# Row-wise loading and reduction of the first adaLN modulation, with the attention steps split into smaller stages on a new tick table

A Trainium2 kernel in Tile, reviewed for correctness before it was run.

## The reference

~~~python
import math
import jax, jax.numpy as jnp
from jax import lax
import numpy as np
D_MODEL = 1024
BATCH = 1
SEQ = 256
DEPTH = 1
HEAD_DIM = 64
SB_HEADS = 8
MB_HEADS = 8
SB_WIDTH = SB_HEADS * HEAD_DIM
MB_WIDTH = MB_HEADS * HEAD_DIM
SB_QBLOCK = 128
MB_BLOCK = 256
MB_TOPK = 3
MB_QCHUNK = 64
REL_BUCKETS = 32
REL_MAX_DIST = 128
IN_WIDTH = 3 * SB_WIDTH + 3 * MB_WIDTH + 2 * D_MODEL
N_EXPERTS = 64
N_GROUPS = 8
TOPK_GROUPS = 4
TOPK_EXPERTS = 8
EXPERT_FF = 256
SHARED_FF = 256
ROUTED_SCALE = 2.5
MOE_ROW_BLOCK = 256
N_MOD = 6
EPS = 1e-6
NEG = -1e30
kernel_name = "hybrid_stickbreak_moba_moe_adaln"
def rms_norm(x, g):
    x32 = x.astype(jnp.float32)
    y = x32 * lax.rsqrt(jnp.mean(x32 * x32, axis=-1, keepdims=True) + EPS)
    return (y * g.astype(jnp.float32)).astype(x.dtype)
def modulate(h, shift, scale):
    return h * (1.0 + scale[:, None, :]) + shift[:, None, :]
def split_heads(t, n_heads):
    b, s, _ = t.shape
    return t.reshape(b, s, n_heads, HEAD_DIM).transpose(0, 2, 1, 3)
def merge_heads(t):
    b, h, s, d = t.shape
    return t.transpose(0, 2, 1, 3).reshape(b, s, h * d)
def t5_bucket(dist):
    n = jnp.maximum(dist, 0)
    max_exact = REL_BUCKETS // 2
    nf = jnp.maximum(n, 1).astype(jnp.float32)
    large = max_exact + (jnp.log(nf / max_exact) / math.log(REL_MAX_DIST / max_exact)
                         * (REL_BUCKETS - max_exact)).astype(jnp.int32)
    large = jnp.minimum(large, REL_BUCKETS - 1)
    return jnp.where(n < max_exact, n, large)
def stick_breaking_attention(q, k, v):
    s_len = q.shape[2]
    scale = HEAD_DIM ** -0.5
    outs = []
    for i in range(s_len // SB_QBLOCK):
        q0 = i * SB_QBLOCK
        kend = q0 + SB_QBLOCK
        qb = q[:, :, q0:kend]
        kb = k[:, :, :kend]
        vb = v[:, :, :kend]
        z = jnp.einsum('bhqd,bhkd->bhqk', qb, kb).astype(jnp.float32) * scale
        qpos = q0 + jnp.arange(SB_QBLOCK)
        kpos = jnp.arange(kend)
        past = kpos[None, :] < qpos[:, None]
        log_beta = jax.nn.log_sigmoid(z)
        log_rest = jnp.where(past, jax.nn.log_sigmoid(-z), 0.0)
        log_skip = lax.cumsum(log_rest, axis=3, reverse=True) - log_rest
        a = jnp.where(past, jnp.exp(log_beta + log_skip), 0.0)
        outs.append(jnp.einsum('bhqk,bhkd->bhqd', a.astype(v.dtype), vb))
    return jnp.concatenate(outs, axis=2)
def moba_attention(q, k, v, rel_bias):
    b, h, s_len, dh = q.shape
    nb = -(-s_len // MB_BLOCK)
    sp = nb * MB_BLOCK
    pad = ((0, 0), (0, 0), (0, sp - s_len), (0, 0))
    kp = jnp.pad(k, pad)
    vp = jnp.pad(v, pad)
    kblk = kp.reshape(b, h, nb, MB_BLOCK, dh)
    vblk = vp.reshape(b, h, nb, MB_BLOCK, dh)
    kbar = jnp.mean(kblk.astype(jnp.float32), axis=3)
    topk = min(MB_TOPK, nb)
    scale = dh ** -0.5
    bi = jnp.arange(b)[:, None, None, None]
    hi = jnp.arange(h)[None, :, None, None]
    hi5 = hi[..., None]
    offs = jnp.arange(MB_BLOCK)
    def chunk(ci):
        q0 = ci * MB_QCHUNK
        qc = lax.dynamic_slice_in_dim(q, q0, MB_QCHUNK, axis=2)
        qpos = q0 + jnp.arange(MB_QCHUNK)
        blk = q0 // MB_BLOCK
        gate = jnp.einsum('bhqd,bhnd->bhqn', qc.astype(jnp.float32), kbar)
        gate = jnp.where(jnp.arange(nb) < blk, gate, NEG)
        _, sel = lax.top_k(gate, topk)
        valid = sel < blk
        ksel = kblk[bi, hi, sel]
        vsel = vblk[bi, hi, sel]
        kpos_sel = sel[..., None] * MB_BLOCK + offs
        bias_sel = rel_bias[hi5, t5_bucket(qpos[:, None, None] - kpos_sel)]
        s_sel = jnp.einsum('bhqd,bhqjnd->bhqjn', qc, ksel).astype(jnp.float32) * scale + bias_sel
        s_sel = jnp.where(valid[..., None], s_sel, NEG).reshape(b, h, MB_QCHUNK, topk * MB_BLOCK)
        k_own = lax.dynamic_slice_in_dim(kp, blk * MB_BLOCK, MB_BLOCK, axis=2)
        v_own = lax.dynamic_slice_in_dim(vp, blk * MB_BLOCK, MB_BLOCK, axis=2)
        dist = qpos[:, None] - (blk * MB_BLOCK + offs)[None, :]
        s_own = jnp.einsum('bhqd,bhnd->bhqn', qc, k_own).astype(jnp.float32) * scale
        s_own = jnp.where(dist >= 0, s_own + rel_bias[:, t5_bucket(dist)], NEG)
        p = jax.nn.softmax(jnp.concatenate([s_sel, s_own], axis=-1), axis=-1)
        p_sel = p[..., :topk * MB_BLOCK].reshape(b, h, MB_QCHUNK, topk, MB_BLOCK)
        p_own = p[..., topk * MB_BLOCK:]
        return (jnp.einsum('bhqjn,bhqjnd->bhqd', p_sel.astype(v.dtype), vsel)
                + jnp.einsum('bhqn,bhnd->bhqd', p_own.astype(v.dtype), v_own))
    outs = lax.map(chunk, jnp.arange(s_len // MB_QCHUNK))
    return outs.transpose(1, 2, 0, 3, 4).reshape(b, h, s_len, dh)
def swiglu(x, w_gate, w_up, w_down):
    return (jax.nn.silu(x @ w_gate) * (x @ w_up)) @ w_down
def moe_ffn(xt, w_router, router_bias, w_gate_e, w_up_e, w_down_e, w_gate_sh, w_up_sh, w_down_sh):
    t = xt.shape[0]
    scores = jax.nn.sigmoid((xt @ w_router).astype(jnp.float32))
    choice = scores + router_bias.astype(jnp.float32)
    grp = choice.reshape(t, N_GROUPS, N_EXPERTS // N_GROUPS)
    grp_score = jnp.sum(lax.top_k(grp, 2)[0], axis=-1)
    _, gidx = lax.top_k(grp_score, TOPK_GROUPS)
    gmask = jnp.any(gidx[..., None] == jnp.arange(N_GROUPS), axis=1)
    emask = jnp.repeat(gmask, N_EXPERTS // N_GROUPS, axis=1)
    _, eidx = lax.top_k(jnp.where(emask, choice, NEG), TOPK_EXPERTS)
    wts = jnp.take_along_axis(scores, eidx, axis=1)
    wts = wts / jnp.sum(wts, axis=-1, keepdims=True) * ROUTED_SCALE
    n_assign = t * TOPK_EXPERTS
    e_flat = eidx.reshape(n_assign)
    tok_flat = jnp.repeat(jnp.arange(t, dtype=jnp.int32), TOPK_EXPERTS)
    w_flat = wts.reshape(n_assign)
    order = jnp.argsort(e_flat)
    e_s = e_flat[order]
    counts = jnp.bincount(e_flat, length=N_EXPERTS)
    start = jnp.cumsum(counts) - counts
    pcounts = (counts + MOE_ROW_BLOCK - 1) // MOE_ROW_BLOCK * MOE_ROW_BLOCK
    pend = jnp.cumsum(pcounts)
    pstart = pend - pcounts
    dest = pstart[e_s] + (jnp.arange(n_assign) - start[e_s])
    n_blk = -(-n_assign // MOE_ROW_BLOCK) + N_EXPERTS
    n_rows = n_blk * MOE_ROW_BLOCK
    tok_buf = jnp.zeros((n_rows,), jnp.int32).at[dest].set(tok_flat[order])
    w_buf = jnp.zeros((n_rows,), jnp.float32).at[dest].set(w_flat[order])
    blk_expert = jnp.minimum(
        jnp.searchsorted(pend, jnp.arange(n_blk) * MOE_ROW_BLOCK, side='right'), N_EXPERTS - 1)
    def body(acc, bidx):
        rows = lax.dynamic_slice_in_dim(tok_buf, bidx * MOE_ROW_BLOCK, MOE_ROW_BLOCK)
        wr = lax.dynamic_slice_in_dim(w_buf, bidx * MOE_ROW_BLOCK, MOE_ROW_BLOCK)
        e = blk_expert[bidx]
        ye = swiglu(xt[rows], w_gate_e[e], w_up_e[e], w_down_e[e]) * wr[:, None]
        return acc.at[rows].add(ye.astype(acc.dtype)), None
    routed, _ = lax.scan(body, jnp.zeros_like(xt), jnp.arange(n_blk))
    return routed + swiglu(xt, w_gate_sh, w_up_sh, w_down_sh)
def setup_inputs(seed: int = 0) -> dict:
    key = jax.random.key(seed)
    ks = jax.random.split(key, 24)
    f32 = jnp.float32
    L, D, E = DEPTH, D_MODEL, N_EXPERTS
    def nrm(k, shape, s):
        return jax.random.normal(k, shape, f32) * s
    return {
        "x": nrm(ks[0], (BATCH, SEQ, D), 1.0),
        "c": nrm(ks[1], (BATCH, D), 1.0),
        "norm1_g": 1.0 + nrm(ks[2], (L, D), 0.05),
        "norm2_g": 1.0 + nrm(ks[3], (L, D), 0.05),
        "w_ada": nrm(ks[4], (L, D, N_MOD * D), 0.5 * D ** -0.5),
        "b_ada": nrm(ks[5], (L, N_MOD * D), 0.02),
        "w_in": nrm(ks[6], (L, D, IN_WIDTH), D ** -0.5),
        "w_branch_sb": nrm(ks[7], (L, SB_WIDTH, D), SB_WIDTH ** -0.5),
        "w_branch_mb": nrm(ks[8], (L, MB_WIDTH, D), MB_WIDTH ** -0.5),
        "w_out": nrm(ks[9], (L, D, D), D ** -0.5),
        "w_router": nrm(ks[10], (L, D, E), D ** -0.5),
        "router_bias": nrm(ks[11], (L, E), 0.01),
        "w_gate_e": nrm(ks[12], (L, E, D, EXPERT_FF), D ** -0.5),
        "w_up_e": nrm(ks[13], (L, E, D, EXPERT_FF), D ** -0.5),
        "w_down_e": nrm(ks[14], (L, E, EXPERT_FF, D), EXPERT_FF ** -0.5),
        "w_gate_sh": nrm(ks[15], (L, D, SHARED_FF), D ** -0.5),
        "w_up_sh": nrm(ks[16], (L, D, SHARED_FF), D ** -0.5),
        "w_down_sh": nrm(ks[17], (L, SHARED_FF, D), SHARED_FF ** -0.5),
        "rel_bias": nrm(ks[18], (MB_HEADS, REL_BUCKETS), 0.5),
        "final_g": 1.0 + nrm(ks[19], (D,), 0.05),
    }
def reference(x, c, norm1_g, norm2_g, w_ada, b_ada, w_in, w_branch_sb, w_branch_mb, w_out,
              w_router, router_bias, w_gate_e, w_up_e, w_down_e, w_gate_sh, w_up_sh, w_down_sh,
              rel_bias, final_g):
    b, s, d = x.shape
    cuts = [SB_WIDTH, 2 * SB_WIDTH, 3 * SB_WIDTH,
            3 * SB_WIDTH + MB_WIDTH, 3 * SB_WIDTH + 2 * MB_WIDTH, 3 * SB_WIDTH + 3 * MB_WIDTH,
            3 * SB_WIDTH + 3 * MB_WIDTH + D_MODEL]
    for l in range(DEPTH):
        mod = jax.nn.silu(c) @ w_ada[l] + b_ada[l]
        shift1, scale1, gate1, shift2, scale2, gate2 = jnp.split(mod, N_MOD, axis=-1)
        h = modulate(rms_norm(x, norm1_g[l]), shift1, scale1)
        proj = h @ w_in[l]
        q_sb, k_sb, v_sb, q_mb, k_mb, v_mb, g_sb, g_mb = jnp.split(proj, cuts, axis=-1)
        o_sb = stick_breaking_attention(split_heads(q_sb, SB_HEADS), split_heads(k_sb, SB_HEADS),
                                        split_heads(v_sb, SB_HEADS))
        o_mb = moba_attention(split_heads(q_mb, MB_HEADS), split_heads(k_mb, MB_HEADS),
                              split_heads(v_mb, MB_HEADS), rel_bias)
        merged = (jax.nn.sigmoid(g_sb) * (merge_heads(o_sb) @ w_branch_sb[l])
                  + jax.nn.sigmoid(g_mb) * (merge_heads(o_mb) @ w_branch_mb[l]))
        x = x + gate1[:, None, :] * (merged @ w_out[l])
        h2 = modulate(rms_norm(x, norm2_g[l]), shift2, scale2)
        y = moe_ffn(h2.reshape(b * s, d), w_router[l], router_bias[l], w_gate_e[l], w_up_e[l],
                    w_down_e[l], w_gate_sh[l], w_up_sh[l], w_down_sh[l]).reshape(b, s, d)
        x = x + gate2[:, None, :] * y
    return rms_norm(x, final_g)
_drawn_inputs = setup_inputs
def setup_inputs(seed=0):
    import zlib
    import numpy as np
    out = dict(_drawn_inputs(seed))
    spreads = {}
    factors = {'norm1_g': 3.45}
    for name, (base, spread) in spreads.items():
        noise = np.random.default_rng([zlib.crc32(name.encode()), seed]).standard_normal(out[name].shape)
        drawn = base * np.exp(spread * noise) if base else spread * noise
        out[name] = __import__('jax').numpy.asarray(drawn.astype(out[name].dtype))
    for name, factor in factors.items():
        out[name] = (out[name] * factor).astype(out[name].dtype)
    return out
~~~

## The kernel before

This version passed the check below.

Parts that the change does not touch are left out, as marked.

~~~python
import math
from contextlib import ExitStack
import numpy as np
import concourse.bass as bass
import concourse.tile as tile
from concourse import mybir
from concourse._compat import with_exitstack
F32 = mybir.dt.float32
F32R = mybir.dt.float32r
BF = mybir.dt.bfloat16
I32 = mybir.dt.int32
U32 = mybir.dt.uint32
AF = mybir.ActivationFunctionType
OP = mybir.AluOpType
AX = mybir.AxisListType
PSUM = bass.MemoryType.PSUM
DRAM = bass.MemoryType.DRAM
D = 1024
NT = 2
NH = 8
DH = 64
NE = 64
FF = 256
EPS = 1e-6
NEG = -1e30
BUCKETS = 32
MAX_DIST = 128
RING = 7
LOOK = 7
SB_AT = ((8, 11, 13), (10, 12, 17), (14, 16, 21), (18, 20, 23))
MB_AT = ((22, 25, 27), (24, 27, 29), (28, 30, 33), (30, 33, 35))
BIAS_AT = (19, 19, 23, 25)
ROW_AT = tuple((3 + 4 * i, 3 + 4 * i, 3 + 4 * i, 5 + 4 * i) for i in range(8))
QK_AFTER = {0: (1, 1), 1: (2, 2), 3: (1, 1), 4: (2, 2)}
VALUES_AT = 10
SH_AT = 8
NFIX = 6
N128 = 4
N64 = 26
TILES = [(64, i) for i in range(0, NFIX, 2)]
_s = [(128, NFIX + i) for i in range(N128)]
_p = [(64, NFIX + N128 + i) for i in range(0, N64, 2)]
_q = [(32, NFIX + N128 + N64 + i) for i in range(0, NE - NFIX - N128 - N64, 4)]
_last = [_q.pop()]
while _s or _q:
    if _q:
        TILES.append(_q.pop(0))
    if _s:
        TILES.append(_s.pop(0))
TILES += _p + _last
CAP = [0] * NE
# ... lines 52 to 55 left out
C_ID, C_IOTA, C_PIO, C_KEY, C_END = 0, 128, 257, 264, 460
M_TRI, M_ONE, M_MASK, M_UST, M_END = 0, 128, 256, 640, 768
def shape_constants():
# ... lines 59 to 61 left out
    a[:, C_IOTA:C_IOTA + 129] = np.arange(129)
    for i, m in enumerate((32, 64, 128)):
        a[:, C_PIO + i] = p % m + 1
    e = np.arange(NE)
# ... lines 66 to 90 left out
def block_kernel(ctx: ExitStack, tc: tile.TileContext, x, c, norm1_g, norm2_g, w_ada, b_ada, w_in,
# ... lines 92 to 94 left out
    P = 128
    mm = nc.tensor.matmul
    EN = mybir.EngineType
    consts = ctx.enter_context(tc.tile_pool(name="consts", bufs=1))
    dram = ctx.enter_context(tc.tile_pool(name="dram", bufs=1, space=DRAM))
    wk = ctx.enter_context(tc.tile_pool(name="wk", bufs=1))
    ring = ["w8"] * RING
    SIZES = {"w8": RING, "whi": 2, "wlo": 2}
    def k8(tag, shape, dtype=F32):
        return wk.tile(shape, dtype, name=tag, tag=tag, bufs=SIZES.get(tag, 1))
    def w8():
        ring.append(ring.pop(0))
        return k8(ring[-1], [P, 2048])
    def join(*tags):
        ring[:0] = tags
    def small(parts=P, width=512, dtype=F32):
        return wk.tile([parts, width], dtype, name="mg", tag="mg", bufs=4)
    cT = consts.tile([P, 8], F32, name="cT")
    nc.scalar.dma_start(cT, c[0].rearrange("(p j) -> p j", j=8))
    ca = consts.tile([P, C_END], F32, name="ca")
    xs = k8("xs", [P, NT, D])
    wr = consts.tile([P, 8, NE], F32, name="wr")
    biasr = consts.tile([P, NE], F32, name="biasr")
    ident = ca[:, C_ID:C_ID + P]
    iota, iota1 = ca[:, C_IOTA:C_IOTA + P], ca[:, C_IOTA + 1:C_IOTA + 1 + P]
    slot_no = {m: ca[:, C_PIO + i:C_PIO + i + 1] for i, m in enumerate((32, 64, 128))}
    identb = consts.tile([P, P], BF, name="identb")
    ustb = consts.tile([P, P], BF, name="ustb")
    onesb = consts.tile([P, P], BF, name="onesb")
    epst = consts.tile([P, 1], F32, name="epst")
    nc.gpsimd.memset(epst, EPS)
    sr = k8("sr", [P, 2, D])
    g2r = k8("g2r", [P, 2, D])
    G2, shift2 = g2r[:, 0], g2r[:, 1]
    gate2 = consts.tile([P, D], F32, name="gate2")
    ss2 = consts.tile([P, 10], F32, name="ss2")
    def load_gu(wg, wu, h):
        w = w8().rearrange("p (g j f) -> p g j f", g=2, j=4)
        nc.sync.dma_start(w[:, 0], wg.rearrange("(p j) f -> p j f", j=8)[:, 4 * h:4 * h + 4])
        nc.sync.dma_start(w[:, 1], wu.rearrange("(p j) f -> p j f", j=8)[:, 4 * h:4 * h + 4])
        return [w[:, :, j, :] for j in range(4)]
    def load_dn(wd):
        w = w8().rearrange("p (j n) -> p j n", j=2)
        nc.sync.dma_start(w, wd.rearrange("(p j) n -> p j n", j=2))
        return w
    h2, h2v, hp3, r1 = [], [], [], []
    pc = ctx.enter_context(ExitStack())
    pc.enter_context(tc.manual_schedule(engines={EN.PE, EN.Activation, EN.DVE}))
    with ExitStack() as pa:
        ps = pa.enter_context(tc.tile_pool(name="ps", bufs=2, reuse_waits="tile", space=PSUM))
        def big():
            return ps.tile([P, 512], F32, name="big", tag="big", bufs=4)
        def att():
            return ps.tile([P, 512], F32, name="att", tag="att", bufs=4)
        views = {"ada": w_ada[0].rearrange("(p j) n -> p j n", j=8),
                 "in": w_in[0].rearrange("(j p) n -> p j n", p=P),
                 "sb": w_branch_sb[0].rearrange("(j p) n -> p j n", p=P),
                 "mb": w_branch_mb[0].rearrange("(j p) n -> p j n", p=P),
                 "out": w_out[0].rearrange("(j p) n -> p j n", p=P)}
        loaded, pair = {}, [None]
        def load(key):
            if key[0] == "x":
                nc.sync.dma_start(xs, x[0].rearrange("(t p) d -> p t d", p=P))
                return
            if key[0] == "ca":
                nc.sync.dma_start(ca, const_a)
                return
            if key[0] == "g2":
                nc.sync.dma_start(G2, norm2_g[0:1].to_broadcast([P, D]))
                return
            if key[0] == "cm":
                nc.sync.dma_start(cm, const_m)
                return
            if key[0] == "adaj":
                w = loaded[key] = w8().rearrange("p (g j n) -> p g j n", g=2, j=8)
                for g, n in enumerate((1, 0)):
                    o = D * n + 128 * key[1]
                    nc.sync.dma_start(w[:, g], views["ada"][:, :, o:o + 128])
                return
            if key[0] == "inj":
                if key[1] % 2 == 0:
                    pair[0] = w8().rearrange("p (j n) -> p j n", j=2)
                w = loaded[key] = pair[0][:, key[1] % 2]
                nc.sync.dma_start(w, views["in"][:, key[1], 0:1024])
                return
            name, n, h = key
            w = loaded[key] = w8()
            nc.sync.dma_start(w.rearrange("p (j n) -> p j n", j=4),
                              views[name][:, h:h + 4, 512 * n:512 * n + 512])
        split = {}
        def split4(key):
            w, hi, lo = loaded.pop(key), k8("whi", [P, 2048], F32R), k8("wlo", [P, 2048], F32R)
            nc.scalar.activation(hi, w, AF.Copy)
            nc.vector.tensor_tensor(lo, w, hi.bitcast(F32), op=OP.subtract)
            split[key] = [(hi[:, 512 * j:512 * j + 512], lo[:, 512 * j:512 * j + 512]) for j in range(4)]
        def split_late(key):
            tags = [["qksb1", "qksb2", "qksb3", "ada"], ["qkmb0", "qkmb1", "qkmb2", "qkmb3"]]
            hi, lo = ([wk.tile([P, 512], F32R, name="late", tag=t, bufs=2 if t == "ada" else 1) for t in a] for a in tags)
            w = loaded.pop(key)
            for j in range(4):
                wj = w[:, 512 * j:512 * j + 512]
                nc.scalar.activation(hi[j], wj, AF.Copy)
                nc.vector.tensor_tensor(lo[j], wj, hi[j].bitcast(F32), op=OP.subtract)
            split[key] = list(zip(hi, lo))
        def mm3(p, aa, ww, start, stop):
            n = len(aa)
            for i in range(n):
                mm(p, aa[i][0], ww[i][0], start=start and i == 0, stop=False)
                mm(p, aa[i][1], ww[i][0], start=False, stop=False)
            for i in range(n):
                mm(p, aa[i][0], ww[i][1], start=False, stop=stop and i == n - 1)
        gate1 = sr[:, 1]
        cm = k8("cm", [P, M_END])
        ones = cm[:, M_ONE:M_ONE + P]
        sbmask = cm[:, M_MASK:M_MASK + 384]
        gb = consts.tile([P, 24], F32, name="gb")
        biasq = consts.tile([P, 8, 2], F32, name="biasq")
        modq = consts.tile([P, 8, 3], F32, name="modq")
        trir = k8("or", [P, 2, P], F32R)
        onesr = trir[:, 1]
        cpad = consts.tile([P, 8, 32], F32, name="cpad")
        nc.gpsimd.memset(cpad, 0.0)
        rows24 = wk.tile([24, P], F32, name="rows24", tag="zs", bufs=4)
        hh = k8("hh", [P, 8, 256], F32R)
        hl = k8("hl", [P, 8, 256], F32R)
        qkv, oT = {}, {}
        vv = k8("vv", [P, 2, NT, 512])
        for i, name in enumerate(("sb", "mb")):
            qk = [k8(f"qk{name}{hp}", [P, 2, 256]) for hp in range(4)]
            qkv[name] = ([a[:, 0] for a in qk], [a[:, 1] for a in qk], vv[:, i])
            oT[name] = {}
        graw = {}
        acc = {}
        def begin():
            nc.scalar.preload_act_table_set("silu_and_others")
            nc.gpsimd.dma_start(rows24[0:8], norm1_g[0].rearrange("(j p) -> j p", p=P))
            nc.gpsimd.dma_start(rows24[8:24], b_ada[0, 0:2 * D].rearrange("(j p) -> j p", p=P))
            nc.scalar.activation(cpad[:, :, 0], cT, AF.Silu)
            nc.scalar.preload_act_table_set("sqrt_and_others")
        def late_consts():
            nc.gpsimd.tensor_copy(identb, ident)
            nc.gpsimd.tensor_copy(ustb, cm[:, M_UST:M_UST + P])
            nc.gpsimd.tensor_copy(onesb, ones)
            nc.vector.memset(wr[:, 0, 0:1], 0.0)
            nc.vector.memset(biasr[:, 0:1], 0.0)
            nc.gpsimd.dma_start(wr, w_router[0].rearrange("(j p) e -> p j e", j=8))
            nc.gpsimd.dma_start(biasr, router_bias[0:1].to_broadcast([P, NE]))
            nc.scalar.activation(trir, cm[:, M_TRI:M_TRI + 2 * P].rearrange("p (i q) -> p i q", i=2), AF.Copy)
        xn, scr = ([a[:, t] for t in range(NT)] for a in (k8("gr0", [P, NT, D]), k8("gr1", [P, NT, D])))
        def norm1():
            ss = consts.tile([P, 6], F32, name="ss")
            nc.scalar.activation(scr[0], xs[:, 0], AF.Square, accum_out=ss[:, 0:1])
            nc.vector.scalar_tensor_tensor(scr[1], xs[:, 1], 1.0, xs[:, 1], op0=OP.mult, op1=OP.mult,
                                           accum_out=ss[:, 1:2])
            nc.scalar.activation(ss[:, 2:4], ss[:, 0:2], AF.Sqrt, scale=1.0 / D, bias=epst)
            nc.scalar.preload_act_table_set("natural_log_exp_and_others")
            nc.vector.reciprocal(ss[:, 4:6], ss[:, 2:4])
            for t in range(NT):
                nc.vector.tensor_scalar(xn[t], xs[:, t], ss[:, 4 + t:5 + t], None, op0=OP.mult)
        def columns():
            p = att()
            nc.tensor.transpose(p[:, 0:24], rows24, ident[0:24, 0:24])
            nc.vector.tensor_copy(gb, p[:, 0:24])
            nc.vector.tensor_scalar(biasq[:, :, 0], gb[:, 16:24], 1.0, None, op0=OP.add)
            nc.vector.tensor_copy(biasq[:, :, 1], gb[:, 8:16])
        xT, ada_p = {}, {}
        def ada(j):
            p = att()
            w = loaded.pop(("adaj", j))
            for g in range(2):
                for k in range(8):
                    i = 32 * (k % 4)
                    mm(p[i:i + 32, 128 * g:128 * g + 128], cpad[:, k, :], w[:, g, k, :], start=k < 4, stop=k >= 4,
                       skip_group_check=True)
            sb = ada_p[j] = wk.tile([P, 256], F32, name="adasb", tag="ada", bufs=2)
            nc.scalar.activation(sb, p[:, 0:256], AF.Copy)
        def turned(j):
            p = xT[j] = att()
            for t in range(NT):
                nc.tensor.transpose(p[:, t * 128:t * 128 + 128], xn[t][:, j * 128:(j + 1) * 128], ident)
        def modulated(j):
            sb, pt = ada_p.pop(j), att()
            for g in range(2):
                nc.tensor.transpose(pt[:, g * 128:(g + 1) * 128], sb[:, g * 128:(g + 1) * 128], ident)
            m = modq[:, j]
            nc.vector.tensor_reduce(m[:, 0:2], pt[:, 0:256].rearrange("p (g q r) -> p g q r", q=4, r=32)[:, :, :, 0],
                                    axis=AX.X, op=OP.add)
            nc.vector.tensor_tensor(m[:, 0:2], m[:, 0:2], biasq[:, j], op=OP.add)
            nc.vector.tensor_tensor(m[:, 2:3], m[:, 0:1], gb[:, j:j + 1], op=OP.mult)
            src = xT.pop(j)[:, 0:256]
            nc.scalar.activation(hh[:, j, :], src, AF.Identity, scale=m[:, 2:3], bias=m[:, 1:2])
            hf = wk.tile([P, 256], F32, name="hf", tag="zs", bufs=4)
            nc.vector.tensor_scalar(hf, src, m[:, 2:3], m[:, 1:2], op0=OP.mult, op1=OP.add)
            nc.vector.tensor_tensor(hl[:, j, :], hf, hh[:, j, :].bitcast(F32), op=OP.subtract)
        def row_hi(j):
            w = loaded[("inj", j)]
            if j % 2 == 0:
                split["hl"] = k8("whi", [P, 2, 2, 512], F32R), k8("wlo", [P, 2, 2, 512], F32R)
            hi, lo = (a[:, j % 2] for a in split["hl"])
            for n in range(2):
                nc.scalar.activation(hi[:, n], w[:, 512 * n:512 * n + 512], AF.Copy)
                split["inj", n, j] = [(hi[:, n], lo[:, n])]
        def row_lo(j):
            w = loaded.pop(("inj", j))
            for n in range(2):
                h, l = split["inj", n, j][0]
                nc.vector.tensor_tensor(l, w[:, 512 * n:512 * n + 512], h.bitcast(F32), op=OP.subtract)
        def first_row(a, b):
            for n in range(2):
                for t in range(NT):
                    if a + b == 0:
                        acc[n, t] = big()
                    mm(acc[n, t], (hh, hl)[a][:, 0, t * 128:(t + 1) * 128], split["inj", n, 0][0][b], start=a + b == 0,
                       stop=False)
        def proj_row(j, n, t):
            ts = slice(t * 128, (t + 1) * 128)
            mm3(acc[n, t], [(hh[:, j, ts], hl[:, j, ts])], split["inj", n, j], False, j == 7)
        rows = {}
        def row_bias(i):
            d = (gate1, shift2, gate2, gate2)[i]
            nc.vector.memset(d[:, 0:1], 0.0)
            nc.gpsimd.dma_start(d, b_ada[0:1, D * (i + 2):D * (i + 3)].to_broadcast([P, D]))
        def row_sums(n, part):
            if part == 0:
                rows[n] = att()
            w = loaded.pop(("ada", n, 4 * part)).rearrange("p (j n) -> p j n", j=4)
            for j in range(4):
                i = 32 * j
                mm(rows[n][i:i + 32, :], cpad[:, 4 * part + j, :], w[:, j, :], start=part == 0, stop=part == 1,
                   skip_group_check=True)
        def row_split(n):
            r = rows[n]
            hi = wk.tile([P, 512], F32R, name="adahi", tag="ada", bufs=2)
            nc.scalar.activation(hi, r, AF.Copy)
            lo = wk.tile([P, 512], F32R, name="adalo", tag="ada", bufs=2)
            nc.vector.tensor_tensor(lo, r, hi.bitcast(F32), op=OP.subtract)
            rows[n] = (hi, lo)
        def row_spread(n):
            p = att()
            hi, lo = rows.pop(n)
            mm(p, onesr, hi, start=True, stop=False)
            mm(p, onesr, lo, start=False, stop=True)
            hs = slice(512 * (n % 2), 512 * (n % 2) + 512)
            d = (gate1, shift2, gate2, gate2)[(n - 4) // 2][:, hs]
            nc.vector.tensor_tensor(d, p, d, op=OP.add)
            if n in (8, 9):
                nc.vector.scalar_tensor_tensor(G2[:, hs], d, 1.0, G2[:, hs], op0=OP.add, op1=OP.mult)
        def proj(n, h, t):
            if h == 0:
                acc[n, t] = big()
            ts = slice(t * 128, (t + 1) * 128)
            mm3(acc[n, t], [(hh[:, h + j, ts], hl[:, h + j, ts]) for j in range(4)], split["in", n, h], h == 0, h == 4)
        qt = {}
        def backwards(a):
            ap = [list(d) for d in a.ap]
            step, n = ap[-1]
            ap[-1] = [-step, n]
            return bass.AP(tensor=a.tensor, offset=a.offset + step * (n - 1), ap=ap)
        def proj_out(n, t):
            p = acc.pop((n, t))
            if n in (0, 1, 3, 4):
                qt[n, t] = small()
# ... lines 357 to 375 left out
        def bias_consts():
# ... lines 377 to 379 left out
            relT = hk["rel"] = consts.tile([BUCKETS + 1, NH], F32, name="relT")
            nc.gpsimd.memset(relT, 1.0)
            nc.gpsimd.dma_start(relT[:BUCKETS, :], rel_bias.rearrange("h b -> b h"))
        def bias_values():
            p = att()
            mm(p[0:NH, 0:384], hk.pop("rel"), hk.pop("cb"), start=True, stop=True)
            bv = small(NH, 384)
            nc.vector.tensor_copy(bv, p[0:NH, 0:384])
            bvd = dram.tile([NH, 384], F32, name="bvd")
            nc.gpsimd.dma_start(bvd, bv)
            hk["d"] = bvd
        hk = {}
        def bias_load(hp):
            hk[hp] = small().rearrange("p (h c) -> p h c", h=2)
            nc.gpsimd.dma_start(hk[hp], bass.AP(tensor=hk["d"].tensor, offset=hk["d"].offset + 768 * hp,
                                                ap=[[1, P], [384, 2], [1, 256]]))
        st = {}
        def sb1(hp):
            q, k, v = qkv["sb"]
            zz = []
            for r in (0, 64):
                z = att()
                mm(z[:, 0:256], k[hp][r:r + 64, 0:128], q[hp][r:r + 64, :], start=True, stop=True)
                mm(z[:, 256:384], k[hp][r:r + 64, 128:256], q[hp][r:r + 64, 128:256], start=True, stop=True)
                zz.append(z)
            s, e = [], []
            for i in range(2):
                s.append(wk.tile([P, 384], F32, name="zs", tag="zs", bufs=4))
                nc.vector.tensor_tensor(s[i], zz[i][:, 0:384], sbmask, op=OP.add)
            for i in range(2):
                e.append(wk.tile([P, 384], F32, name="e", tag="e", bufs=3))
                nc.scalar.activation(e[i], s[i], AF.Abs)
                nc.scalar.activation(e[i], e[i], AF.Exp, scale=-1.0)
                nc.scalar.activation(e[i], e[i], AF.Ln, bias=1.0)
                nc.vector.scalar_tensor_tensor(e[i], s[i], 0.0, e[i], op0=OP.max, op1=OP.add)
            er = k8(f"gr{hp % 2}", [P, 4, 512], F32R)[:, :, 0:384]
            for i in range(2):
                nc.scalar.activation(er[:, 2 * i], e[i], AF.Copy)
                nc.vector.tensor_tensor(er[:, 2 * i + 1], e[i], er[:, 2 * i].bitcast(F32), op=OP.subtract)
            st["sb", hp] = (s, e, er)
        def sb2(hp):
            s, e, er = st["sb", hp]
            for i in range(2):
                p = att()
                for k in range(2):
                    mm(p[:, 0:384], trir[:, 0], er[:, 2 * i + k], start=k == 0, stop=False, skip_group_check=True)
                mm(p[:, 128:256], ones, e[i][:, 256:384], start=False, stop=True, skip_group_check=True)
                nc.vector.tensor_tensor(s[i], s[i], p[:, 0:384], op=OP.subtract)
                nc.scalar.activation(s[i], s[i], AF.Exp)
        def heads_out(name, hp):
            aa, v = st.pop((name, hp))[0], qkv[name][2]
            po = att()
            for i in range(2):
                h, r = 2 * hp + i, 64 * i
                mm(po[r:r + 64, 0:256], v[:, 0, h * 64:h * 64 + 64], aa[i][:, 0:256], start=True,
                   stop=False, skip_group_check=True)
            for i in range(2):
                h, r = 2 * hp + i, 64 * i
                mm(po[r:r + 64, 128:256], v[:, 1, h * 64:h * 64 + 64], aa[i][:, 256:384], start=False,
                   stop=True, skip_group_check=True)
            o = k8(f"qk{name}{hp}", [P, 2, 256], F32R)
            oT[name][hp] = (o[:, 0], o[:, 1])
            nc.scalar.activation(o[:, 0], po[:, 0:256], AF.Copy)
            nc.vector.tensor_tensor(o[:, 1], po[:, 0:256], o[:, 0].bitcast(F32), op=OP.subtract)
        def mb1(hp):
            q, k, v = qkv["mb"]
            bias = hk.pop(hp)
            zz = []
            for r in (0, 64):
                z = att()
                mm(z[:, 0:128], q[hp][r:r + 64, 0:128], k[hp][r:r + 64, 0:128], start=True, stop=True)
                mm(z[:, 128:384], q[hp][r:r + 64, 128:256], k[hp][r:r + 64, :], start=True, stop=True)
                zz.append(z)
            ss, pp = [], []
            mx = wk.tile([P, 12], F32, name="mx", bufs=2)
            for i in range(2):
                s = wk.tile([P, 384], F32, name="s", tag="zs", bufs=4)
                nc.vector.tensor_tensor(s[:, 0:128], zz[i][:, 0:128], bias[:, i, 128:256], op=OP.add)
                nc.vector.tensor_tensor(s[:, 128:384], zz[i][:, 128:384], bias[:, i, :], op=OP.add)
                nc.vector.tensor_reduce(mx[:, 2 * i:2 * i + 1], s[:, 0:128], axis=AX.X, op=OP.max, negate=True)
                nc.vector.tensor_reduce(mx[:, 2 * i + 1:2 * i + 2], s[:, 128:384], axis=AX.X, op=OP.max, negate=True)
                ss.append(s)
            for i in range(2):
                pr = wk.tile([P, 384], F32, name="e", tag="e", bufs=3)
                s = ss[i]
                nc.scalar.activation(pr[:, 0:128], s[:, 0:128], AF.Exp, bias=mx[:, 2 * i:2 * i + 1],
                                     accum_out=mx[:, 4 + 2 * i:5 + 2 * i])
                nc.scalar.activation(pr[:, 128:384], s[:, 128:384], AF.Exp, bias=mx[:, 2 * i + 1:2 * i + 2],
                                     accum_out=mx[:, 5 + 2 * i:6 + 2 * i])
                pp.append(pr)
            nc.vector.reciprocal(mx[:, 8:12], mx[:, 4:8])
            for i in range(2):
                nc.vector.tensor_scalar(pp[i][:, 0:128], pp[i][:, 0:128], mx[:, 8 + 2 * i:9 + 2 * i], None,
                                        op0=OP.mult)
                nc.vector.tensor_scalar(pp[i][:, 128:384], pp[i][:, 128:384], mx[:, 9 + 2 * i:10 + 2 * i], None,
                                        op0=OP.mult)
            st["mb", hp] = (ss, pp)
        def mb2(hp):
            ss, pp = st["mb", hp]
            for i in range(2):
                pt = att()
                for b in range(3):
                    nc.tensor.transpose(pt[:, b * 128:(b + 1) * 128], pp[i][:, b * 128:(b + 1) * 128], ident)
                nc.scalar.activation(ss[i].rearrange("p (b q) -> p b q", b=3),
                                     backwards(pt[:, 0:384].rearrange("p (b q) -> p b q", b=3)), AF.Copy)
        def sigmoids(g):
            for t in range(NT):
                nc.scalar.activation(graw[g, t], graw[g, t], AF.Sigmoid)
            if g:
                nc.scalar.preload_act_table_set("sqrt_and_others")
        mT = {}
        mg = {}
        def branch(g, half, t):
            name = ("sb", "mb")[g]
            p = big()
            ts = slice(t * 128, (t + 1) * 128)
            mm3(p, [(oT[name][j][0][:, ts], oT[name][j][1][:, ts]) for j in range(4)], split[name, half, 0], True, True)
            m = small()
            nc.vector.tensor_tensor(m, p, graw[g, t][:, half * 512:half * 512 + 512], op=OP.mult)
            if g:
                nc.vector.tensor_tensor(mg[half, t], mg[half, t], m, op=OP.add)
            else:
                mg[half, t] = m
# ... lines 503 to 515 left out
        def outp(half, h, t):
# ... lines 517 to 521 left out
            if h:
# ... lines 523 to 526 left out
                nc.vector.tensor_tensor(tmp, acc.pop((half, t)), gate1[:, hs], op=OP.mult)
                nc.vector.tensor_tensor(xs[:, t, hs], xs[:, t, hs], tmp, op=OP.add)
                if not (half and t):
                    squares(half, t)
        def squares(half, t):
            hs = slice(half * 512, half * 512 + 512)
            sq = small()
            nc.scalar.activation(sq, xs[:, t, hs], AF.Square, accum_out=ss2[:, 2 * half + t:2 * half + t + 1])
            e = nc.vector if half else nc.gpsimd
            e.tensor_tensor(h2[t][:, hs], xs[:, t, hs], G2[:, hs], op=OP.mult)
        def norm2(t):
            nc.scalar.activation(ss2[:, 6 + t:7 + t], ss2[:, 2 + t:3 + t], AF.Sqrt, scale=1.0 / D,
                                 bias=ss2[:, 4 + t:5 + t])
            nc.vector.reciprocal(ss2[:, 8 + t:9 + t], ss2[:, 6 + t:7 + t])
            for hs in (slice(0, 512), slice(512, D)):
                nc.vector.scalar_tensor_tensor(h2[t][:, hs], h2[t][:, hs], ss2[:, 8 + t:9 + t], shift2[:, hs],
                                               op0=OP.mult, op1=OP.add)
        def part(t, k):
            src = h2v[t] if k == 0 else r1[t]
            nc.scalar.activation(hp3[t][k], src, AF.Copy)
            n = 4 if t and k == 0 else 8
            nc.gpsimd.tensor_tensor((hp3[t][2] if k else r1[t])[:, 0:n], src[:, 0:n], hp3[t][k][:, 0:n], op=OP.subtract)
        def second_half(t):
            nc.vector.tensor_tensor(r1[t][:, 4:8], h2v[t][:, 4:8], hp3[t][0][:, 4:8], op=OP.subtract)
# ... lines 551 to 554 left out
            hp3.extend(([k8("qksb0", [P, 8, P], BF)], []))
            r1.extend(a.rearrange("p (j q) -> p j q", j=8) for a in (sr[:, 0], sr[:, 1]))
        plan = []
        def do(f, *args, keys=()):
            plan.append((keys, lambda: f(*args)))
        do(begin)
        do(norm1, keys=[("x",)])
        do(ada, 0, keys=[("adaj", 0), ("ca",)])
        do(turned, 0)
        do(columns)
        do(row_hi, 0, keys=[("inj", 0)])
        do(modulated, 0)
        do(row_lo, 0)
        do(turned, 1)
        do(first_row, 0, 0)
        do(row_hi, 1, keys=[("inj", 1)])
        do(row_lo, 1)
        do(ada, 1, keys=[("adaj", 1)])
        do(first_row, 1, 0)
        do(modulated, 1)
        do(first_row, 0, 1)
        for j in range(1, 7):
            do(ada, j + 1, keys=[("adaj", j + 1)])
            do(proj_row, j, 0, 0)
            do(turned, j + 1)
            do(modulated, j + 1)
            do(row_hi, j + 1, keys=[("inj", j + 1)])
            do(row_lo, j + 1)
            do(proj_row, j, 0, 1)
            do(proj_row, j, 1, 0)
            do(proj_row, j, 1, 1)
        do(late_consts, keys=[("cm",)])
        do(bias_consts)
        at_tick = {}
        def at(tick, f, *args, keys=()):
            at_tick.setdefault(tick, []).append((keys, lambda: f(*args)))
        units = [(0, 7, 0), (0, 7, 1), (1, 7, 0), (1, 7, 1)]
        units += [(n, h, t) for n in range(2, 10) for h in (0, 4) for t in range(NT)]
        for i, (n, h, t) in enumerate(units):
            if h and n in (0, 1, 3, 4):
                at(i + QK_AFTER[n][t], transposed, n, t)
        for p in range(4):
            for name, ticks, one, two in (("sb", SB_AT[p], sb1, sb2), ("mb", MB_AT[p], mb1, mb2)):
                at(ticks[0], one, p)
                at(ticks[1], two, p)
                at(ticks[2], heads_out, name, p)
        at(3, lambda: load(("g2",)))
        for i in range(4):
            at(2 + 8 * i, row_bias, i)
        at(VALUES_AT, bias_values)
        for i in range(4):
            at(BIAS_AT[i], bias_load, i)
        for i, ticks in enumerate(ROW_AT):
            n = 4 + i
            at(ticks[0], row_sums, n, 0, keys=[("ada", n, 0)])
            at(ticks[1], row_sums, n, 1, keys=[("ada", n, 4)])
            at(ticks[2], row_split, n)
            at(ticks[3], row_spread, n)
        for i, (n, h, t) in enumerate(units):
            if t == 0 and i > 0:
                nxt = units[i + 2] if i + 2 < len(units) else None
                key = ("in", nxt[0], nxt[1]) if nxt else ("sb", 0, 0)
                do(split4, key, keys=[key])
            if h == 7:
                do(proj_row, 7, n, t)
            else:
                do(proj, n, h, t)
            if h:
                do(proj_out, n, t)
            plan.extend(at_tick.pop(i, ()))
        for i in sorted(at_tick):
            plan.extend(at_tick[i])
        do(join, "vv")
        bunits = [(g, half, t) for half in range(2) for g in range(2) for t in range(NT)]
        for i, (g, half, t) in enumerate(bunits):
            if t == 0:
                nxt = bunits[i + 2] if i + 2 < len(bunits) else None
                key = (("sb", "mb")[nxt[0]], nxt[1], 0) if nxt else ("out", 0, 0)
                do(split4, key, keys=[key])
            if i == 0:
                do(sigmoids, 0)
# ... lines 636 to 640 left out
        do(join, "gr1")
        do(split4, ("out", 0, 4), keys=[("out", 0, 4)])
        do(outp, 0, 0, 0)
        do(merged, 1, 0)
# ... lines 645 to 668 left out
    ps = ctx.enter_context(tc.tile_pool(name="ps2", bufs=1, reuse_waits="tile", space=PSUM))
    HALVES = ((0, 512), (512, 512))
    CUTS = ((0, 512), (512, 256), (768, 256))
    accs = [[ps.tile([P, 512], F32, name=f"acc{t}{h}") for h in range(2)] for t in range(NT)]
    def rot():
        return ps.tile([P, 512], F32, name="rot", tag="rot", bufs=3)
    def gub():
        return ps.tile([P, 512], F32, name="gu", tag="gu", bufs=1)
    def sm(name, shape, dtype=F32, bufs=1):
        return wk.tile(shape, dtype, name=name, tag=name, bufs=bufs)
# ... lines 679 to 687 left out
    fold = wk.tile([P, NE], F32, name="fold", tag="zs", bufs=4)
# ... lines 689 to 710 left out
    def copy_logits(t):
        lg = wk.tile([P, 128], F32, name="lg", tag="ada", bufs=2)
# ... lines 713 to 718 left out
    def choose(t):
        tmp = wk.tile([P, 384], F32, name="tmp", tag="e", bufs=3)
# ... lines 721 to 748 left out
    def rank():
        p = pps.pop("p")
        kr = wk.tile([NE, NE], F32, name="kr", tag="zs", bufs=4)
# ... lines 752 to 765 left out
    def past_capacity():
# ... lines 767 to 770 left out
        key = wk.tile([NE, 2, NE], F32, name="key", tag="ada", bufs=2)
# ... lines 772 to 783 left out
        late = wk.tile([P, NE, 4], F32, name="late", tag="ada", bufs=2)
# ... lines 785 to 790 left out
        ranks = wk.tile([1, NE], I32, name="ranks", tag="zs", bufs=4)
# ... lines 792 to 818 left out
    late_d = dram.tile([P, NE, 4], F32, name="late_d")
    ranks_d = dram.tile([1, NE], I32, name="ranks_d")
    order_d = dram.tile([1, NE], I32, name="order_d")
    def late_expert(k):
# ... lines 823 to 832 left out
        for first in (0, 128):
# ... lines 834 to 836 left out
            S = wk.tile([P, NT, 128], BF, name="S", tag="zs", bufs=4)
# ... lines 838 to 844 left out
            ST = wk.tile([P, 256], F32R, name="ST", tag="e", bufs=3)
# ... lines 846 to 872 left out
    def swiglu(p):
        sg = wk.tile([P, FF], F32, name="sg", tag="zs", bufs=4)
# ... lines 875 to 882 left out
    def hidden_T(sg):
# ... lines 884 to 886 left out
        at = wk.tile([P, 2, P], F32, name="at", tag="zs", bufs=4)
# ... lines 888 to 907 left out
    def slots(i):
# ... lines 909 to 911 left out
        S = wk.tile([P, NT, n, cap], BF, name="S", tag="zs", bufs=4)
# ... lines 913 to 977 left out
    def slot_map(i):
# ... lines 979 to 986 left out
        ST = wk.tile([P, 256], F32R, name="ST", tag="e", bufs=3)
        nc.vector.tensor_scalar(ST, pq[:, 0:256], slot_no[cap], None, op0=OP.is_equal)
        wsl = sm("wsl", [P, 1], bufs=2)
        scr = wk.tile([P, 256], F32, name="scr", tag="zs", bufs=4)
        nc.vector.scalar_tensor_tensor(scr, ST.bitcast(F32), 1.0, pq[:, 256:512], op0=OP.mult, op1=OP.mult,
                                       accum_out=wsl)
        return ST, wsl
    def down_cut(py, at, wd, cap, c, steps):
        o, n = c
        for jj, s in steps:
# ... lines 997 to 999 left out
    def weighted(py, wsl, c):
        o, n = c
        y = wk.tile([P, 512], F32, name="y", tag="ada", bufs=2)[:, 0:n]
        nc.vector.scalar_tensor_tensor(y, py[:, 0:n], wsl, gate2[:, o:o + n], op0=OP.mult, op1=OP.mult)
        return y
    def split_y(y):
# ... lines 1006 to 1009 left out
        return yh, yl
    def down(at, wd, cap, wsl):
        ys = []
        for c in HALVES:
# ... lines 1014 to 1017 left out
    def sums(t, c):
        o, n = c
        return accs[t][o // 512][:, o % 512:o % 512 + n]
    def scatter_cut(ST, y, c, stop=False):
        for k, part in enumerate(y):
            for t in range(NT):
# ... lines 1024 to 1026 left out
    def scatter(ST, ys):
        for c, y in zip(HALVES, ys):
            scatter_cut(ST, y, c)
    def last_down(at, wd, cap, wsl, ST):
        ys = []
        for i, c in enumerate(CUTS):
# ... lines 1033 to 1062 left out
    S = slots(0)
# ... lines 1064 to 1072 left out
    def final_gain(w):
        one = wk.tile([1, P], F32, name="one", tag="zs", bufs=4)
# ... lines 1075 to 1098 left out
    for i in range(len(TILES)):
# ... lines 1100 to 1108 left out
        else:
# ... lines 1110 to 1112 left out
            S = slots(i + 1)
# ... lines 1114 to 1135 left out
_INS = ['x', 'c', 'norm1_g', 'norm2_g', 'w_ada', 'b_ada', 'w_in', 'w_branch_sb', 'w_branch_mb', 'w_out',
        'w_router', 'router_bias', 'w_gate_e', 'w_up_e', 'w_down_e', 'w_gate_sh', 'w_up_sh', 'w_down_sh',
        'rel_bias', 'final_g']
def kernel(**inputs):
# ... lines 1140 to 1146 left out
    for n, a in host.items():
        arrays[f"in_{n}_dram"] = a
        args.append(nc.dram_tensor(f"in_{n}_dram", a.shape, mybir.dt.from_np(a.dtype), kind="ExternalInput").ap())
    args.append(nc.dram_tensor("out_0_dram", (1, 256, D), F32, kind="ExternalOutput").ap())
# ... lines 1151 to 1155 left out
~~~

## The change

The shift and scale for the first norm are now computed from eight sets of `w_ada` rows. These accumulate in one PSUM bank, one 512-column group per 32-partition quadrant, and four small matmuls against columns of the identity turn the result into per-partition columns. The transposes of `xn` are packed two to a bank, and the special first projection row becomes an ordinary `proj_row`. The vector-heavy tails of `sb1` and `mb1` become `sb_parts` and `mb_norm`, placed one tick later so that no engine waits in place. Some bias loads move earlier.

~~~diff
--- before.py
+++ after.py
@@ -26,14 +26,14 @@
 BUCKETS = 32
 MAX_DIST = 128
 RING = 7
 LOOK = 7
-SB_AT = ((8, 11, 13), (10, 12, 17), (14, 16, 21), (18, 20, 23))
-MB_AT = ((22, 25, 27), (24, 27, 29), (28, 30, 33), (30, 33, 35))
+SB_AT = ((8, 9, 11, 13), (10, 11, 13, 17), (14, 15, 17, 21), (18, 19, 21, 23))
+MB_AT = ((22, 23, 25, 27), (24, 25, 27, 29), (28, 29, 31, 33), (30, 31, 33, 35))
 BIAS_AT = (19, 19, 23, 25)
 ROW_AT = tuple((3 + 4 * i, 3 + 4 * i, 3 + 4 * i, 5 + 4 * i) for i in range(8))
 QK_AFTER = {0: (1, 1), 1: (2, 2), 3: (1, 1), 4: (2, 2)}
-VALUES_AT = 10
+VALUES_AT = 9
 SH_AT = 8
 NFIX = 6
 N128 = 4
 N64 = 26
@@ -120,8 +120,10 @@
     slot_no = {m: ca[:, C_PIO + i:C_PIO + i + 1] for i, m in enumerate((32, 64, 128))}
     identb = consts.tile([P, P], BF, name="identb")
     ustb = consts.tile([P, P], BF, name="ustb")
     onesb = consts.tile([P, P], BF, name="onesb")
+    onec = consts.tile([P, 1], F32, name="onec")
+    nc.gpsimd.memset(onec, 1.0)
     epst = consts.tile([P, 1], F32, name="epst")
     nc.gpsimd.memset(epst, EPS)
     sr = k8("sr", [P, 2, D])
     g2r = k8("g2r", [P, 2, D])
@@ -164,19 +166,17 @@
                 return
             if key[0] == "cm":
                 nc.sync.dma_start(cm, const_m)
                 return
-            if key[0] == "adaj":
-                w = loaded[key] = w8().rearrange("p (g j n) -> p g j n", g=2, j=8)
-                for g, n in enumerate((1, 0)):
-                    o = D * n + 128 * key[1]
-                    nc.sync.dma_start(w[:, g], views["ada"][:, :, o:o + 128])
-                return
             if key[0] == "inj":
                 if key[1] % 2 == 0:
                     pair[0] = w8().rearrange("p (j n) -> p j n", j=2)
                 w = loaded[key] = pair[0][:, key[1] % 2]
                 nc.sync.dma_start(w, views["in"][:, key[1], 0:1024])
+                return
+            if key[0] == "adk":
+                w = loaded[key] = w8()
+                nc.sync.dma_start(w, views["ada"][:, key[1], 0:2 * D])
                 return
             name, n, h = key
             w = loaded[key] = w8()
             nc.sync.dma_start(w.rearrange("p (j n) -> p j n", j=4),
@@ -222,9 +222,9 @@
         for i, name in enumerate(("sb", "mb")):
             qk = [k8(f"qk{name}{hp}", [P, 2, 256]) for hp in range(4)]
             qkv[name] = ([a[:, 0] for a in qk], [a[:, 1] for a in qk], vv[:, i])
             oT[name] = {}
-        graw = {}
+        graw, rows = {}, {}
         acc = {}
         def begin():
             nc.scalar.preload_act_table_set("silu_and_others")
             nc.gpsimd.dma_start(rows24[0:8], norm1_g[0].rearrange("(j p) -> j p", p=P))
@@ -256,33 +256,39 @@
             nc.tensor.transpose(p[:, 0:24], rows24, ident[0:24, 0:24])
             nc.vector.tensor_copy(gb, p[:, 0:24])
             nc.vector.tensor_scalar(biasq[:, :, 0], gb[:, 16:24], 1.0, None, op0=OP.add)
             nc.vector.tensor_copy(biasq[:, :, 1], gb[:, 8:16])
-        xT, ada_p = {}, {}
-        def ada(j):
+        xT = {}
+        def turned(j):
             p = att()
-            w = loaded.pop(("adaj", j))
-            for g in range(2):
-                for k in range(8):
-                    i = 32 * (k % 4)
-                    mm(p[i:i + 32, 128 * g:128 * g + 128], cpad[:, k, :], w[:, g, k, :], start=k < 4, stop=k >= 4,
-                       skip_group_check=True)
-            sb = ada_p[j] = wk.tile([P, 256], F32, name="adasb", tag="ada", bufs=2)
-            nc.scalar.activation(sb, p[:, 0:256], AF.Copy)
-        def turned(j):
-            p = xT[j] = att()
-            for t in range(NT):
-                nc.tensor.transpose(p[:, t * 128:t * 128 + 128], xn[t][:, j * 128:(j + 1) * 128], ident)
+            for i in range(2):
+                xT[j + i] = p[:, 256 * i:256 * i + 256]
+                for t in range(NT):
+                    nc.tensor.transpose(xT[j + i][:, t * 128:t * 128 + 128], xn[t][:, (j + i) * 128:(j + i + 1) * 128],
+                                        ident)
+        def mod_sums(j):
+            if j == 0:
+                rows["m"] = big()
+            w = loaded.pop(("adk", j))
+            for n in range(4):
+                mm(rows["m"][32 * n:32 * n + 32, :], cpad[:, j, :], w[:, 512 * n:512 * n + 512], start=j == 0,
+                   stop=j == 7, skip_group_check=True)
+        def shift_scale():
+            sb = wk.tile([P, 512], F32, name="adasb", tag="ada", bufs=2)
+            nc.scalar.activation(sb, rows.pop("m"), AF.Copy)
+            p = big()
+            firsts = ident.rearrange("p (n r) -> p n r", r=32)[:, :, 0]
+            for k in range(4):
+                mm(p[:, 4 * k:4 * k + 4], sb[:, 128 * k:128 * k + 128], firsts, start=True, stop=True,
+                   skip_group_check=True)
+            p = p[:, 0:16].rearrange("p (k i u) -> p i u k", k=4, i=2)
+            m = modq.rearrange("p (u k) i -> p u k i", u=2)
+            bq = biasq.rearrange("p (u k) i -> p u k i", u=2)
+            nc.vector.tensor_tensor(m[:, :, :, 1], p[:, 0], bq[:, :, :, 1], op=OP.add)
+            nc.vector.tensor_tensor(m[:, :, :, 0], p[:, 1], bq[:, :, :, 0], op=OP.add)
+            nc.vector.tensor_tensor(modq[:, :, 2], modq[:, :, 0], gb[:, 0:8], op=OP.mult)
         def modulated(j):
-            sb, pt = ada_p.pop(j), att()
-            for g in range(2):
-                nc.tensor.transpose(pt[:, g * 128:(g + 1) * 128], sb[:, g * 128:(g + 1) * 128], ident)
-            m = modq[:, j]
-            nc.vector.tensor_reduce(m[:, 0:2], pt[:, 0:256].rearrange("p (g q r) -> p g q r", q=4, r=32)[:, :, :, 0],
-                                    axis=AX.X, op=OP.add)
-            nc.vector.tensor_tensor(m[:, 0:2], m[:, 0:2], biasq[:, j], op=OP.add)
-            nc.vector.tensor_tensor(m[:, 2:3], m[:, 0:1], gb[:, j:j + 1], op=OP.mult)
-            src = xT.pop(j)[:, 0:256]
+            m, src = modq[:, j], xT.pop(j)
             nc.scalar.activation(hh[:, j, :], src, AF.Identity, scale=m[:, 2:3], bias=m[:, 1:2])
             hf = wk.tile([P, 256], F32, name="hf", tag="zs", bufs=4)
             nc.vector.tensor_scalar(hf, src, m[:, 2:3], m[:, 1:2], op0=OP.mult, op1=OP.add)
             nc.vector.tensor_tensor(hl[:, j, :], hf, hh[:, j, :].bitcast(F32), op=OP.subtract)
@@ -298,30 +304,24 @@
             w = loaded.pop(("inj", j))
             for n in range(2):
                 h, l = split["inj", n, j][0]
                 nc.vector.tensor_tensor(l, w[:, 512 * n:512 * n + 512], h.bitcast(F32), op=OP.subtract)
-        def first_row(a, b):
-            for n in range(2):
-                for t in range(NT):
-                    if a + b == 0:
-                        acc[n, t] = big()
-                    mm(acc[n, t], (hh, hl)[a][:, 0, t * 128:(t + 1) * 128], split["inj", n, 0][0][b], start=a + b == 0,
-                       stop=False)
         def proj_row(j, n, t):
             ts = slice(t * 128, (t + 1) * 128)
-            mm3(acc[n, t], [(hh[:, j, ts], hl[:, j, ts])], split["inj", n, j], False, j == 7)
-        rows = {}
+            if j == 0:
+                acc[n, t] = big()
+            mm3(acc[n, t], [(hh[:, j, ts], hl[:, j, ts])], split["inj", n, j], j == 0, j == 7)
         def row_bias(i):
             d = (gate1, shift2, gate2, gate2)[i]
             nc.vector.memset(d[:, 0:1], 0.0)
             nc.gpsimd.dma_start(d, b_ada[0:1, D * (i + 2):D * (i + 3)].to_broadcast([P, D]))
-        def row_sums(n, part):
-            if part == 0:
+        def row_sums(n, h):
+            if h == 0:
                 rows[n] = att()
-            w = loaded.pop(("ada", n, 4 * part)).rearrange("p (j n) -> p j n", j=4)
+            w = loaded.pop(("ada", n, h)).rearrange("p (j n) -> p j n", j=4)
             for j in range(4):
                 i = 32 * j
-                mm(rows[n][i:i + 32, :], cpad[:, 4 * part + j, :], w[:, j, :], start=part == 0, stop=part == 1,
+                mm(rows[n][i:i + 32, :], cpad[:, h + j, :], w[:, j, :], start=h == 0, stop=h == 4,
                    skip_group_check=True)
         def row_split(n):
             r = rows[n]
             hi = wk.tile([P, 512], F32R, name="adahi", tag="ada", bufs=2)
@@ -410,8 +410,12 @@
                 e.append(wk.tile([P, 384], F32, name="e", tag="e", bufs=3))
                 nc.scalar.activation(e[i], s[i], AF.Abs)
                 nc.scalar.activation(e[i], e[i], AF.Exp, scale=-1.0)
                 nc.scalar.activation(e[i], e[i], AF.Ln, bias=1.0)
+            st["sb", hp] = (s, e)
+        def sb_parts(hp):
+            s, e = st["sb", hp]
+            for i in range(2):
                 nc.vector.scalar_tensor_tensor(e[i], s[i], 0.0, e[i], op0=OP.max, op1=OP.add)
             er = k8(f"gr{hp % 2}", [P, 4, 512], F32R)[:, :, 0:384]
             for i in range(2):
                 nc.scalar.activation(er[:, 2 * i], e[i], AF.Copy)
@@ -466,8 +470,11 @@
                                      accum_out=mx[:, 4 + 2 * i:5 + 2 * i])
                 nc.scalar.activation(pr[:, 128:384], s[:, 128:384], AF.Exp, bias=mx[:, 2 * i + 1:2 * i + 2],
                                      accum_out=mx[:, 5 + 2 * i:6 + 2 * i])
                 pp.append(pr)
+            st["mb", hp] = (ss, pp, mx)
+        def mb_norm(hp):
+            ss, pp, mx = st["mb", hp]
             nc.vector.reciprocal(mx[:, 8:12], mx[:, 4:8])
             for i in range(2):
                 nc.vector.tensor_scalar(pp[i][:, 0:128], pp[i][:, 0:128], mx[:, 8 + 2 * i:9 + 2 * i], None,
                                         op0=OP.mult)
@@ -557,27 +564,23 @@
         plan = []
         def do(f, *args, keys=()):
             plan.append((keys, lambda: f(*args)))
         do(begin)
+        do(mod_sums, 0, keys=[("adk", 0)])
+        do(mod_sums, 1, keys=[("adk", 1)])
         do(norm1, keys=[("x",)])
-        do(ada, 0, keys=[("adaj", 0), ("ca",)])
-        do(turned, 0)
-        do(columns)
+        do(mod_sums, 2, keys=[("adk", 2)])
+        do(columns, keys=[("ca",)])
+        for j in range(3, 8):
+            if j > 3:
+                do(turned, 2 * j - 8)
+            do(mod_sums, j, keys=[("adk", j)])
+        do(shift_scale)
+        do(modulated, 0)
         do(row_hi, 0, keys=[("inj", 0)])
-        do(modulated, 0)
         do(row_lo, 0)
-        do(turned, 1)
-        do(first_row, 0, 0)
-        do(row_hi, 1, keys=[("inj", 1)])
-        do(row_lo, 1)
-        do(ada, 1, keys=[("adaj", 1)])
-        do(first_row, 1, 0)
-        do(modulated, 1)
-        do(first_row, 0, 1)
-        for j in range(1, 7):
-            do(ada, j + 1, keys=[("adaj", j + 1)])
+        for j in range(7):
             do(proj_row, j, 0, 0)
-            do(turned, j + 1)
             do(modulated, j + 1)
             do(row_hi, j + 1, keys=[("inj", j + 1)])
             do(row_lo, j + 1)
             do(proj_row, j, 0, 1)
@@ -593,22 +596,22 @@
         for i, (n, h, t) in enumerate(units):
             if h and n in (0, 1, 3, 4):
                 at(i + QK_AFTER[n][t], transposed, n, t)
         for p in range(4):
-            for name, ticks, one, two in (("sb", SB_AT[p], sb1, sb2), ("mb", MB_AT[p], mb1, mb2)):
-                at(ticks[0], one, p)
-                at(ticks[1], two, p)
-                at(ticks[2], heads_out, name, p)
+            for name, ticks, *steps in (("sb", SB_AT[p], sb1, sb_parts, sb2), ("mb", MB_AT[p], mb1, mb_norm, mb2)):
+                for tick, f in zip(ticks, steps):
+                    at(tick, f, p)
+                at(ticks[3], heads_out, name, p)
         at(3, lambda: load(("g2",)))
         for i in range(4):
-            at(2 + 8 * i, row_bias, i)
+            at((0, 8, 16, 26)[i], row_bias, i)
         at(VALUES_AT, bias_values)
         for i in range(4):
             at(BIAS_AT[i], bias_load, i)
         for i, ticks in enumerate(ROW_AT):
             n = 4 + i
             at(ticks[0], row_sums, n, 0, keys=[("ada", n, 0)])
-            at(ticks[1], row_sums, n, 1, keys=[("ada", n, 4)])
+            at(ticks[1], row_sums, n, 4, keys=[("ada", n, 4)])
             at(ticks[2], row_split, n)
             at(ticks[3], row_spread, n)
         for i, (n, h, t) in enumerate(units):
             if t == 0 and i > 0:
~~~

## The check

The check is the build for the chip, then a run in the instruction-level simulator with its race detector on. The run must end, and the outputs must be finite and agree with the reference within bounds. The ways it can end:

A. it passes
B. a data race: two accesses to the same memory (SBUF, PSUM or DRAM) that nothing orders, a PSUM bank conflict among them
C. a semaphore race: a wait that different increments can meet, or an increment or clear that is not ordered with a wait and can change what the wait sees
D. deadlock or hang: instructions wait on each other for ever, whether the build finds the cycle, the simulator stops, or the run times out
E. NaN or inf turns up in an output or on the way
F. wrong values: finite, but they differ from the reference by more than the check allows
G. a read of memory that was never written or still holds another tile's data, or an access out of bounds
H. the build refuses the kernel: no space, an operand or instruction that the hardware rules do not allow, or a check of the builder such as low-precision accumulation
I. the chip stops the program with an error

## The review, before the run

**Modulation layout.** `mod_sums` puts `mod[512n+c]` in row `32n`, because only column 0 of each `cpad[:, j, :]` is non-zero. All 128 rows and 512 columns of the bank are written, so `adasb` holds no unwritten data. `start=j == 0` is issued once per quadrant, and the quadrants' written-bits are independent.

In `shift_scale`, `firsts` picks identity columns 0, 32, 64 and 96. So `p[m, 4k+n]` is `mod[512n+128k+m]`. With n = 2i+u, i selects shift or scale, and the block index is j = 4u+k. That matches `"p (u k) i -> p u k i"`. Slot 1 receives shift and `biasq[..., 1]`. Slot 0 receives scale and the bias plus one. Slot 2 is the product with norm1_g, as before.

The four `start=True` matmuls share one bank, but none accumulates. By the Trainium skill's page on PSUM, `first_mm` clears bits and not data, so the earlier columns survive. `sb1` already relies on this with its two starts per `z`.

**PSUM slots.** The `big` tag has four slots. The order is `rows["m"]`, the `shift_scale` result, then four accumulators, and the last two reuse slots whose readers come earlier. The `att` tag also has four. `columns` takes one and the `turned` calls take four, the last reusing the `columns` slot after its DVE copies. `modulated` no longer needs `att`, and nothing else asks for one until the ticks start. ACT and DVE reads of a shared `xT` bank are within one tile, where the framework orders them.

**Weight ring.** The eight `adk` tiles use seven `w8` slots. For its slot, `adk7` waits only for `mod_sums(0)`. Loads and uses run in the same order. The number of keys is unchanged, so `join` sees the same phase. `whi` and `wlo` allocations still follow the last `proj_row` of the pair two back.

**`e` tag, three slots.** This deserves the least trust.
- `sb1(1)` at tick 10 wants a fourth tile while the two of hp 0 live until `sb2(0)` at tick 11. ACT stalls on its second `Abs`. PE reaches `sb2(0)` without later ACT work: unit 11's weights were split earlier, `er` came at tick 9, and `att` slots are freed by DVE. The old table had the same overlap.
- `mb1(1)` at 24 against `mb2(0)` at 25 is also as before.
- `mb1(3)` at 30 against `mb2(2)`, now at 31, is a new overlap. Unit 31 is `(8,4,1)`, with its accumulator allocated and its weights split earlier. `mb_norm(2)` ran at 29. The `att` tiles of tick 29 were evacuated before the stall. PE can transpose `pp[0]` and free the slot.
- At ticks 11, 25 and 31 the list order puts `sb2`/`mb2` of the older pair before `sb_parts`/`mb_norm` of the newer one.

**Other buffers.** `zs` holds at most four score tiles, as before. `gr0` is last read by `sb2(2)` at 17 and `gr1` by `sb2(3)` at 21; the gate rows cannot be written before units 22 and 30, the first outputs of n = 6 and n = 8. `mx` has two slots and lives one tick past `mb1`. `adasb` is released before `row_split(4)`.

**State tuples.** The old closing `st[...] = (ss, pp)` and `(s, e, er)` lines now end `mb_norm` and `sb_parts`. The unpacking in `mb2` and `sb2` therefore still fits.

**Row biases.** Ticks 0, 8 and 16 precede the spreads at 5, 13 and 21. Tick 26 follows the last scale2 spread at 25, so `gate2` is not overwritten early. `row_sums` with h in {0, 4} matches its keys and its start and stop flags.

**Numerics.** Only the order of an fp32 sum changes. Multiplying by identity columns leaves values as they are. A flipped expert choice is possible but remote.

**Space.** `onec` is written and never read. It costs one small SBUF tile, and the budget is fairly full, which leaves a slight build risk. The strided moving operand `firsts` is an ordinary access pattern.

Chances: A 0.88, B 0.01, C 0.01, D 0.04, E 0.01, F 0.02, G 0.01, H 0.02, I 0.00.

Forecast: A.

## The result

The version passed the check. It also gave the right result on a Trainium2 chip.

## Which parts matter

Each of these was run through the same check:

- the change without its part at lines 124 to 173 (from `epst = consts.tile([P, 1], F32, name="epst")`) of the kernel before: passed the check

## Why

The version passed, and the run with lines 124 to 173 left out also passed. That part adds `onec` and removes the `adaj` load branch. No printed line reads `onec`, and no plan entry carries an `adaj` key any more, so neither bears on the result. The rest of the explanation comes from the code.

**Four sums in one bank.** `mod_sums` keeps four accumulation groups open at once in `rows["m"]`, each with `start=j == 0`. They write `rows["m"][32 * n:32 * n + 32, :]`, one quadrant each. The Trainium skill's PSUM page says a first matmul clears written-bits over the bank and only the quadrants it writes, so no group touches another's. Had two groups sat in one quadrant of the bank at disjoint columns, the second start would have cleared the first's bits, and the first's j = 1 matmul would have overwritten its j = 0 sum: wrong values. The 32-column `cpad[:, j, :]` also writes every row of the bank, so no NaN meets a zero of `firsts`.

**The index map.** Group n sits in row 32n, and `firsts` picks columns 0, 32, 64 and 96, so `p[m, 4k+n]` holds `mod[512n+128k+m]`. With n = 2i + u, `"p (k i u) -> p i u k"` gives i = 0 for shift and i = 1 for scale, and `"p (u k) i"` gives j = 4u + k. Exchanging i and u would have mixed shift with scale, with nothing to report it but the comparison.

**PSUM slots.** `big` has four. `rows["m"]` and the result of `shift_scale` are read before the third and fourth accumulators need their slots. `att` serves `columns` and four `turned` calls. The fifth tile reuses the first, which DVE copied out earlier.

**The `e` tag, three slots.** Three waits point forward in code order. The one at tick 24, where `mb1(1)` needs the slot of `pp[0]` of pair 0, last read by `mb2(0)` at tick 25, stands as in the old table, and `mb_norm(0)` runs at 23. The other two:
- At tick 10, `sb1(1)` needs the slot of `e[0]` of pair 0, whose last reader is `sb2(0)` at tick 11. ACT is the waiter. PE's matmuls there need `er`, which ACT and DVE wrote in `sb_parts(0)` at tick 9, ahead of the wait. With `sb_parts(0)` at tick 11 instead, `er` would have stood behind the stalled `Abs`, and PE and ACT would have waited on each other.
- At tick 30, `mb1(3)` needs the slot of `pp[0]` of pair 2, last read by `mb2(2)` at tick 31. The old table had `mb2(2)` first within tick 30, so this overlap is new. `mb_norm(2)` ran at 29 on DVE. Unit 31 is `(8, 4, 1)`, whose weights were split at unit 28. PE therefore reaches the transposes without later ACT work.

**Handing over state.** `sb1` stores `(s, e)`, and the kept line at the end of `sb_parts` stores `(s, e, er)` for `sb2`. `mb_norm` restores `(ss, pp)` for `mb2`. `zip(ticks, steps)` ends after three steps, and `ticks[3]` places `heads_out`.

**`gate2` used twice.** It holds scale2 until `row_spread` of n = 9 at tick 25. The next `row_bias` comes at 26. At tick 24 it would have loaded over scale2 before that spread.

**Not settled.** No run moved a tick or a slot count, so the failing variants above are not run. The loader and the buffers behind `graw` lie in lines left out. Whether the change is faster is not shown.

## On a chip

The chip run gave the right result, so the reliance on quadrant-wise written-bits held there, as the Trainium skill's PSUM page reports from measurement. A simulator pass alone leaves open the chip's rounding and real engine timing; nothing shown measures either separately.

## The review in hindsight

The forecast was right. The deciding step was the walk through the three `e` slots. At ticks 10 and 30 the review set the waiter against the later reader of the slot and asked whether PE needed ACT work queued behind the stall ("`er` came at tick 9", "`mb_norm(2)` ran at 29"). It took the overlap at ticks 24 and 25 as unchanged. It found that the overlap at ticks 30 and 31 was new and closed it with unit 31's weights.

The index map and the quadrant argument for `mod_sums` were both worked out from the code. The remark that `onec` is never read agrees with the run that left it out; the small build risk attached to it did not materialise.

The statement that the gate rows cannot be written before units 22 and 30 rests on which buffers `graw` takes. Those lines are left out, so it was an inference, but the result does not contradict it.

## What to carry to other kernels

When a stage is cut in two and given its own tick, list for each rotating tag the tick of each tile's first write and the tick of the last access, read or write, of the tile whose slot it takes. Where the first write comes first, check that this last access needs nothing, directly or through another engine, that the stalled engine issues after the wait. When several accumulations that are open at once share a PSUM bank, check that each has its own 32-partition quadrant, or that only the first matmul issued in that bank and quadrant clears the bits and the accumulations use disjoint columns, or (on trn2) that the region was set to 0 first and no matmul clears the bits. When a reduction is laid out anew, carry one element from load to final column through every rearrange.
